# A change to a kernel

A Trainium2 kernel in raw Bass. Each change is traced through the code before it is run; then its result is given, and at the end why.

## The inputs

From the reference program:

~~~python
D_MODEL = 1024
BATCH = 1
SEQ = 128
DEPTH = 2
DEC_BATCH = 1
DEC_SEQ = 256
PAST_LEN = 128
GRID_W = 64
D_FOURIER = 256
N_FOURIER_GROUPS = 4
FOURIER_GROUP_DIM = D_FOURIER // N_FOURIER_GROUPS
NA_HEADS = 8
NA_HEAD_DIM = 64
D_NA = NA_HEADS * NA_HEAD_DIM
NA_MAX_ROWS = 8
NA_COLS = 16
NA_COL_BLOCK = 16
NA_BAND = 32
POOL_WINDOWS = (2, 4, 8, 16)
N_POOL_GROUPS = 4
D_POOL = 256
POOL_GROUP_DIM = D_POOL // N_POOL_GROUPS
D_IN = D_FOURIER + 3 * D_NA + D_POOL
IN_SPLITS = (D_FOURIER, D_FOURIER + D_NA, D_FOURIER + 2 * D_NA, D_FOURIER + 3 * D_NA)
N_BRANCHES = 3
PEER_HEADS = 8
PEER_N_KEYS = 128
PEER_N_EXPERTS = PEER_N_KEYS * PEER_N_KEYS
PEER_D_KEY = 256
PEER_TOPK = 16
TOKEN_BLOCK = 128
DENSE_BLOCK_THRESHOLD = 2048
EPS = 1e-6
NEG_INF = -1e30
kernel_name = "hybrid_dit_fnet_natten_pool_peer_step"
_drawn_inputs = setup_inputs
def setup_inputs(seed: int = 0) -> dict:
    key = jax.random.key(seed)
    ks = jax.random.split(key, 32)
    def nrm(k, shape, scale):
        return jax.random.normal(k, shape, jnp.float32) * scale
    return {
        "x_prompt": nrm(ks[0], (BATCH, SEQ, D_MODEL), 1.0),
        "x_sample": nrm(ks[1], (DEC_BATCH, DEC_SEQ, D_MODEL), 1.0),
        "cache_k": nrm(ks[2], (DEC_BATCH, DEPTH, NA_HEADS, PAST_LEN, NA_HEAD_DIM), 1.0),
        "cache_v": nrm(ks[3], (DEC_BATCH, DEPTH, NA_HEADS, PAST_LEN, NA_HEAD_DIM), 1.0),
        "c": nrm(ks[4], (DEC_BATCH, D_MODEL), 1.0),
        "c_ctx": nrm(ks[5], (D_MODEL,), 1.0),
        "w_ada": nrm(ks[6], (DEPTH, D_MODEL, 6 * D_MODEL), D_MODEL ** -0.5),
        "b_ada": nrm(ks[7], (DEPTH, 6 * D_MODEL), 0.02),
        "g_attn": 1.0 + nrm(ks[8], (DEPTH, D_MODEL), 0.02),
        "g_ffn": 1.0 + nrm(ks[9], (DEPTH, D_MODEL), 0.02),
        "w_in": nrm(ks[10], (DEPTH, D_MODEL, D_IN), D_MODEL ** -0.5),
        "w_fourier": nrm(ks[11], (DEPTH, D_FOURIER, D_MODEL), D_FOURIER ** -0.5),
        "w_pool_grp": nrm(ks[12], (DEPTH, N_POOL_GROUPS, POOL_GROUP_DIM, POOL_GROUP_DIM), POOL_GROUP_DIM ** -0.5),
        "pool_scale": 1.0 + nrm(ks[13], (DEPTH, D_POOL), 0.02),
        "w_pool": nrm(ks[14], (DEPTH, D_POOL, D_MODEL), D_POOL ** -0.5),
        "rel_bias": nrm(ks[15], (DEPTH, NA_HEADS, 2 * NA_MAX_ROWS - 1, 2 * NA_COLS - 1), 0.1),
        "w_attn": nrm(ks[16], (DEPTH, D_NA, D_MODEL), D_NA ** -0.5),
        "w_gate": nrm(ks[17], (DEPTH, D_MODEL, N_BRANCHES * D_MODEL), D_MODEL ** -0.5),
        "b_gate": nrm(ks[18], (DEPTH, N_BRANCHES * D_MODEL), 0.02),
        "w_out": nrm(ks[19], (DEPTH, D_MODEL, D_MODEL), D_MODEL ** -0.5),
        "peer_wq": nrm(ks[20], (DEPTH, D_MODEL, PEER_HEADS * PEER_D_KEY), D_MODEL ** -0.5),
        "peer_keys": nrm(ks[21], (DEPTH, PEER_HEADS, 2, PEER_N_KEYS, PEER_D_KEY // 2), (PEER_D_KEY // 2) ** -0.5),
        "peer_u": nrm(ks[22], (DEPTH, PEER_N_EXPERTS, D_MODEL), D_MODEL ** -0.5),
        "peer_v": nrm(ks[23], (DEPTH, PEER_N_EXPERTS, D_MODEL), PEER_HEADS ** -0.5),
        "g_final": 1.0 + nrm(ks[24], (D_MODEL,), 0.02),
    }
def setup_inputs(seed=0):
    import zlib
    import numpy as np
    out = dict(_drawn_inputs(seed))
    spreads = {}
    factors = {'pool_scale': 3.218, 'rel_bias': 4.103, 'b_gate': 4.513, 'g_final': 7.979, 'g_ffn': 3.432}
    for name, (base, spread) in spreads.items():
        noise = np.random.default_rng([zlib.crc32(name.encode()), seed]).standard_normal(out[name].shape)
        drawn = base * np.exp(spread * noise) if base else spread * noise
        out[name] = __import__('jax').numpy.asarray(drawn.astype(out[name].dtype))
    for name, factor in factors.items():
        out[name] = (out[name] * factor).astype(out[name].dtype)
    return out
~~~

## The kernel

This version passes the check below. Parts that the changes do not touch are left out, as marked.

~~~python
from contextlib import ExitStack
import concourse.bass as bass
from concourse import mybir
from concourse.alu_op_type import AluOpType as ALU
F32 = mybir.dt.float32
F32R = mybir.dt.float32r
U32 = mybir.dt.uint32
ACT = mybir.ActivationFunctionType
AX = mybir.AxisListType.X
P = 128
D = 1024
DEPTH = 2
TB = 3
T = TB * P
KC = D // P
HEADS = 8
DH = 64
GRID = 64
RB = 15 * 31
KEYS = 128
TOPK = 16
EPS = 1e-6
UW = 1024
HB = 512
SLOTS = 4
U_ADA = 0
U_IN = U_ADA + 6 * KC
U_GF = U_IN + 2 * KC
U_WF = U_GF + KC
U_GP = U_WF + 2
U_WP = U_GP + KC
U_GA = U_WP + 2
U_WA = U_GA + KC
U_OUT = U_WA + 4
U_Q = U_OUT + KC
U_PEER = U_Q + 2 * KC
UNITS = U_PEER + 2 * KEYS
PAIRS = UNITS // 2
assert UNITS % SLOTS == 0
C_ADA = 0
C_IN = C_ADA + 12
C_GF = C_IN + 12
C_WF = C_GF + 6
C_GP = C_WF + 6
C_WP = C_GP + 6
C_GA = C_WP + 6
C_WA = C_GA + 6
C_OUT = C_WA + 6
C_Q = C_OUT + 6
C_V = C_Q + 12
ACCS = C_V + 6
assert ACCS % 6 == 0
STEPS = HEADS * TB
X_MOD = 0
X_HT = X_MOD + 8
X_ZT = X_HT + KC
X_FC = X_ZT + 10
X_FP = X_FC + TB
X_PD = X_FP + 2
X_PY = X_PD + 2
X_ATT = X_PY + 2
X_MT = X_ATT + 3 * STEPS
X_H2 = X_MT + KC
X_QT = X_H2 + KC
X_SC = X_QT + 16
X_IT = X_SC + 12
X_G = X_IT + TB
X_U = X_G + T // 4
AUXS = X_U + KEYS
assert AUXS % 2 == 0
GT = 16
GN = 8
GGROUPS = KEYS // GN
BODY = 2 * GN
def att_order():
    order = []
    for i in range(STEPS + 2):
        order.append([(kind, j) for kind, j in (("s", i), ("t", i - 1), ("v", i - 2)) if 0 <= j < STEPS])
    return order
ATT = att_order()
ATT_USE = {}
# ... lines 82 to 84 left out
def build(nc, a, o):
    with ExitStack() as ctx:
        def sb(name, shape, dt=F32):
            return ctx.enter_context(nc.sbuf_tensor(name, shape, dt))
        def sem(name):
            return ctx.enter_context(nc.semaphore(name))
        X = sb("x", [P, TB, D])
        Z = sb("z", [P, TB, 2 * D])
        Zf = Z[:].rearrange("p t n -> p (t n)")
        XN = Zf[:, 0:TB * D].rearrange("p (t n) -> p t n", t=TB)
        HRAW = Zf[:, TB * D:2 * TB * D].rearrange("p (k t) -> p k t", k=KC)
        M = Z[:, :, 0:D]
        GCH = Zf.rearrange("p (s t n) -> p s t n", s=2, n=GN)
        LTh = sb("lt_hi", [P, KC, T], F32R)
        LTl = sb("lt_lo", [P, KC, T], F32R)
        BTh = sb("bt_hi", [P, 8, T], F32R)
        BTl = sb("bt_lo", [P, 8, T], F32R)
        raw = sb("raw", [P, SLOTS, UW])
        whi = sb("whi", [P, SLOTS, UW], F32R)
        wlo = sb("wlo", [P, SLOTS, UW], F32R)
        U = sb("u", [P, 13568])
        def part(at, n, **k):
            v = U[:, at:at + n]
            return v.rearrange(*k["r"][:1], **k["r"][1]) if "r" in k else v
        BADA = part(0, 6 * D)
        MODR = part(6 * D, 6 * D)
        GTB = part(0, TB * D, r=("p (t n) -> p t n", dict(t=TB)))
        ZFT = part(0, 2 * T, r=("p (c t) -> p c t", dict(c=2)))
        ZCS = part(768, TB * 512, r=("p (t c n) -> p t c n", dict(t=TB, c=2)))
        DT = part(2304, 2 * T, r=("p (c t) -> p c t", dict(c=2)))
        XTMP = part(0, 512)
        QT = part(3072, 4 * T, r=("p (c t) -> p c t", dict(c=4)))
        KT = part(4608, 4 * T, r=("p (c t) -> p c t", dict(c=4)))
        BIAS = part(6144, 4096, r=("p (b h n) -> p b h n", dict(b=2, h=HEADS)))
        S = part(10240, 768, r=("p (s n) -> p s n", dict(s=2)))
        PR = part(11008, 768, r=("p (s n) -> p s n", dict(s=2)))
        PT = part(11776, 768, r=("p (s k q) -> p s k q", dict(s=2, k=3)))
        KCT = part(12544, 512, r=("p (c n) -> p c n", dict(c=4)))
        VC = part(13056, 512)
        KEYT = part(0, 16 * KEYS, r=("p (h n) -> p h n", dict(h=16)))
        PQT = part(2048, 16 * T, r=("p (h t) -> p h t", dict(h=16)))
        CAND = part(2048, 2048, r=("p (h a b) -> p h a b", dict(h=HEADS, a=TOPK)))
        OH = part(4096, 2048, r=("p (h k a) -> p h k a", dict(h=HEADS, k=TOPK)))
        STG = part(4096, 4096, r=("p (s g t n) -> p s g t n", dict(s=2, g=GGROUPS, t=GT)))
        GATE2 = part(2048, 2048, r=("p (c n) -> p c n", dict(c=2)))
        SV = part(8192, 256, r=("p (h k) -> p h k", dict(h=16)))
        SI = part(8448, 256, r=("p (h k) -> p h k", dict(h=16))).bitcast(U32)
        SIF = part(8704, 256, r=("p (h q k) -> p h q k", dict(h=HEADS, q=2)))
        TOP = part(8960, 128, r=("p (h k) -> p h k", dict(h=HEADS)))
        POS = part(9088, 128, r=("p (h k) -> p h k", dict(h=HEADS))).bitcast(U32)
        PA = part(9216, 128, r=("p (h k) -> p h k", dict(h=HEADS))).bitcast(U32)
        PB = part(9344, 128, r=("p (h k) -> p h k", dict(h=HEADS))).bitcast(U32)
        PAB = part(9472, 256, r=("p (q h k) -> p q h k", dict(q=2, h=HEADS)))
        SEL = part(9728, 384, r=("p (q h k) -> p q h k", dict(q=3, h=HEADS)))
        SELf = part(9728, 384, r=("p (q m) -> p q m", dict(q=3)))
        SELT = part(10112, 3 * T, r=("p (q t) -> p q t", dict(q=3)))
        HOT = part(11264, 1024, r=("p (s q n) -> p s q n", dict(s=4, q=2)))
        ACTB = part(12288, 768, r=("p (s t) -> p s t", dict(s=2)))
        GFIN = part(0, D)
        ident = sb("ident", [P, P])
        iota = sb("iota", [P, P])
# ... lines 146 to 152 left out
        cond = sb("cond", [P, 2, KC])
# ... lines 154 to 162 left out
        acc = [ctx.enter_context(nc.psum_tensor(f"acc{i}", [P, HB], F32)) for i in range(6)]
        aux = [ctx.enter_context(nc.psum_tensor(f"aux{i}", [P, HB], F32)) for i in range(2)]
        gate_rows = nc.dram_tensor("gate_rows", (2, 2, D), F32, kind="Internal").ap()
        gmat = nc.dram_tensor("gmat", (GGROUPS, P, T * GN), F32, kind="Internal").ap()
        bias_rows = nc.dram_tensor("bias_rows", (DEPTH * HEADS, GRID, RB), F32, kind="Internal").ap()
        toeplitz = nc.dram_tensor("toeplitz", (DEPTH, GRID, HEADS, 7 * GRID), F32, kind="Internal").ap()
        pair_landed = [sem("pair_landed0"), sem("pair_landed1")]
        hi_ready = sem("hi_ready")
        lo_ready = sem("lo_ready")
        unit_used = sem("unit_used")
        acc_done = sem("acc_done")
        acc_free = sem("acc_free")
        aux_done = sem("aux_done")
        aux_free = sem("aux_free")
# ... lines 177 to 180 left out
        toeplitz_stored = sem("toeplitz_stored")
        silu_ready = sem("silu_ready")
        layer_free = sem("layer_free")
        bada_landed = sem("bada_landed")
        cols_landed = sem("cols_landed")
        cond_ready = sem("cond_ready")
        modr_ready = sem("modr_ready")
# ... lines 188 to 219 left out
        hot_ready = sem("hot_ready")
# ... lines 221 to 223 left out
        group_landed = [sem("group_landed0"), sem("group_landed1")]
        act_ready = sem("act_ready")
        w_ready = sem("w_ready")
# ... lines 227 to 229 left out
        NSTG = T // GT
        block = ctx.enter_context(nc.Block())
        def accum(use):
            return acc[use % 6]
        @block.sync
        def _(sp):
            for t, src in ((ident, "ident"), (iota, "iota"), (mask, "mask"), (dft_c, "dft_c"), (dft_p, "dft_p"),
                           (dft_s, "dft_s"), (pool_p, "pool_p"), (pool_s, "pool_s"), (cond, "cond")):
                sp.dma_start(t[:], a[src]).then_inc(const_landed, 16)
            sp.dma_start(X[:, 0, :], a["x_prompt"]).then_inc(x_landed, 16)
            sp.dma_start(X[:, 1:3, :], a["x_sample"].rearrange("(b p) n -> p b n", p=P)).then_inc(x_landed, 16)
            with sp.Fori(0, DEPTH) as l:
                def pairs(u0, u1, source):
                    for i, u in enumerate(range(u0, u1, 2)):
                        q = u // 2
                        sp.wait_ge(lo_ready, l * UNITS + u + 2)
                        sp.dma_start(raw[:, u % SLOTS:u % SLOTS + 2, :], source(i)).then_inc(pair_landed[q % 2], 16)
                def rows(w, n0):
                    v = w[bass.ds(l, 1)].rearrange("o (k s p) n -> p (o k) s n", p=P, s=2)
                    return lambda i: v[:, i, :, n0:n0 + UW]
                sp.wait_ge(layer_free, l + 1)
                sp.dma_start(BADA, a["b_ada"][bass.ds(l, 1)].to_broadcast([P, 6 * D])).then_inc(bada_landed, 16)
                sp.dma_start(gcol[:], a["gcol"][bass.ds(l, 1)].rearrange("o p s k -> (o p) s k")).then_inc(cols_landed, 16)
                sp.dma_start(pscale[:], a["pool_scale"][bass.ds(l, 1)].rearrange("o p s -> (o p) s")).then_inc(cols_landed, 16)
                for g in range(4):
                    sp.dma_start(wpg[64 * (g % 2):64 * (g % 2) + 64, g // 2, 64 * (g % 2):64 * (g % 2) + 64],
                                 a["w_pool_grp"][bass.ds(l, 1), g].rearrange("o c e -> (o c) e")).then_inc(cols_landed, 16)
                for p in range(6):
                    pairs(U_ADA + p * KC, U_ADA + (p + 1) * KC, rows(a["w_ada"], p * D))
                    if p == 3:
                        sp.wait_ge(modr_ready, l * 6 + 3)
                        for s in range(2):
                            sp.dma_start(gate_rows[0, s:s + 1, :], MODR[64 * s:64 * s + 1, 2 * D:3 * D]).then_inc(rows_stored, 16)
                pairs(U_IN, U_IN + 4, rows(a["w_in"], 0))
                sp.wait_ge(modr_ready, l * 6 + 6)
                for s in range(2):
                    sp.dma_start(gate_rows[1, s:s + 1, :], MODR[64 * s:64 * s + 1, 5 * D:6 * D]).then_inc(rows_stored, 16)
# ... lines 267 to 269 left out
                for b in range(2):
                    for r2 in range(2):
                        r = 2 * b + r2
                        sp.dma_start(BIAS[64 * r2:64 * r2 + 64, b],
                                     toeplitz[bass.ds(l, 1), :, :, (3 - r) * GRID:(7 - r) * GRID]
                                     .rearrange("o q h n -> (o q) h n")).then_inc(att_landed, 16)
                sp.dma_start(KCT, a["cache_k"][bass.ds(l, 1)].rearrange("o p c n -> (o p) c n")).then_inc(att_landed, 16)
                sp.dma_start(VC.rearrange("p (h d) -> p h d", h=HEADS),
                             a["cache_v"][bass.ds(l, 1)].rearrange("o h k d -> (o k) h d")).then_inc(att_landed, 16)
                v = a["w_in"][bass.ds(l, 1)].rearrange("o (k s p) n -> p (o k) s n", p=P, s=2)
                pairs(U_IN + 4, U_IN + 8, lambda i: v[:, i + 2, :, 0:UW])
# ... lines 281 to 286 left out
                sp.wait_ge(four_done, l + 1)
                sp.dma_start(GTB, a["b_gate"][bass.ds(l, 1), 0:1, :].to_broadcast([P, TB, D])).then_inc(bgate_landed, 16)
                wg = a["w_gate"][bass.ds(l, 1)].rearrange("o (k s p) n -> p (o k) s n", p=P, s=2)
                pairs(U_GF + 4, U_WF, lambda i: wg[:, i + 2, :, 0:UW])
# ... lines 291 to 297 left out
                sp.wait_ge(gtb_free, l * 3 + 2)
                sp.dma_start(GTB, a["b_gate"][bass.ds(l, 1), 1:2, :].to_broadcast([P, TB, D])).then_inc(bgate_landed, 16)
                pairs(U_GA + 4, U_WA, lambda i: wg[:, i + 2, :, UW:2 * UW])
                pairs(U_WA, U_OUT, rows(a["w_attn"], 0))
                sp.wait_ge(att_done, l + 1)
                for s in range(2):
                    sp.dma_start(Z[:, s, D:2 * D], gate_rows[0, s:s + 1, :].to_broadcast([P, D])).then_inc(gate1_landed, 16)
                pairs(U_OUT, U_Q, rows(a["w_out"], 0))
                pairs(U_Q, U_Q + 4, rows(a["peer_wq"], 0))
                sp.wait_ge(out_done, l + 1)
                sp.dma_start(KEYT, a["keys"][bass.ds(l, 1)].rearrange("o p h n -> (o p) h n")).then_inc(keys_landed, 16)
                wq = a["peer_wq"][bass.ds(l, 1)].rearrange("o (k s p) n -> p (o k) s n", p=P, s=2)
                pairs(U_Q + 4, U_Q + 8, lambda i: wq[:, i + 2, :, 0:UW])
# ... lines 311 to 318 left out
                    sp.wait_ge(stage_stored[s], l * (8 * NSTG) + 8 * NSTG)
                for s in range(2):
                    sp.dma_start(GATE2[:, s, :], gate_rows[1, s:s + 1, :].to_broadcast([P, D])).then_inc(gate2_landed, 16)
                with sp.Fori(0, KEYS // BODY) as i:
                    for k in range(BODY // 2):
                        n = 2 * k
                        if n % GN == 0:
                            s = n // GN
                            sp.wait_ge(w_ready, l * KEYS + i * BODY + n - (GN if s else 0) + 1)
                            sp.dma_start(GCH[:, s].rearrange("p t n -> p (t n)"),
                                         gmat[bass.ds(i * 2 + s, 1)].rearrange("o p n -> (o p) n")).then_inc(group_landed[s], 16)
                        q = U_PEER + 4 * k
                        sp.wait_ge(lo_ready, l * UNITS + i * (2 * BODY) + q + 2)
                        sp.dma_start(raw[:, 0:2, :], a["ut"][bass.ds(l * KEYS + i * BODY + n, 2)].rearrange("s p n -> p s n")).then_inc(pair_landed[0], 16)
                        sp.wait_ge(lo_ready, l * UNITS + i * (2 * BODY) + q + 4)
                        sp.dma_start(raw[:, 2:4, :], a["peer_v"][bass.ds(l * P, P), bass.ds(i * BODY + n, 2), :]).then_inc(pair_landed[1], 16)
            sp.wait_ge(layer_free, DEPTH + 1)
            sp.dma_start(GFIN, a["g_final"].to_broadcast([P, D])).then_inc(gfin_landed, 16)
            sp.wait_ge(y_ready, 1)
            sp.dma_start(o["y_prompt"], X[:, 0, :]).then_inc(y_stored, 16)
# ... lines 339 to 342 left out
        def _(pool):
            pool.sem_inc(lo_ready, SLOTS)
            pool.wait_ge(start_ready, 1)
            def root(n):
                pool.wait_ge(ms_ready, n)
                pool.tensor_tensor(rstd[:], ms[:], nhalf[:], ALU.pow).then_inc(rstd_ready, 1)
            def lo(value, slot):
                pool.wait_ge(hi_ready, value)
                pool.tensor_tensor(wlo[:, slot], raw[:, slot], whi[:, slot].bitcast(F32), ALU.subtract).then_inc(lo_ready, 1)
            with pool.Fori(0, DEPTH) as l:
                root(l * 2 + 1)
                with pool.Fori(0, (U_Q + 4) // 4) as i:
                    for s in range(SLOTS):
                        lo(l * UNITS + i * 4 + s + 1, s)
                root(l * 2 + 2)
                with pool.Fori(0, (UNITS - U_Q - 4) // 4) as i:
                    for s in range(SLOTS):
                        lo(l * UNITS + i * 4 + U_Q + 4 + s + 1, s)
            root(2 * DEPTH + 1)
        @block.scalar
        def _(act):
# ... lines 364 to 367 left out
            for n in range(DEPTH):
                for h in range(HEADS):
                    src = bass.AP(tensor=bias_rows.tensor, offset=(n * HEADS + h) * GRID * RB + 4 * 31 + 15,
                                  ap=[[RB - 1, GRID], [31, 7], [1, GRID]])
                    act.dma_start(toeplitz[n, :, h, :].rearrange("q (r k) -> q r k", r=7), src).then_inc(toeplitz_stored, 16)
            act.wait_ge(const_landed, 16 * 9)
            act.activation(cond[:], cond[:], ACT.Silu).then_inc(silu_ready, 1)
            with act.Fori(0, DEPTH) as l:
                def hi(u):
                    q = u // 2
                    act.wait_ge(pair_landed[q % 2], l * (8 * PAIRS) + 16 * (q // 2 + 1))
                    act.wait_ge(unit_used, l * UNITS + u + 1)
                    act.activation(whi[:, u % SLOTS], raw[:, u % SLOTS], ACT.Copy).then_inc(hi_ready, 1)
                for u in range(0, U_GF):
                    hi(u)
                def exps(i):
                    n = P if i % TB == 0 else T
                    act.wait_ge(s_ready, l * STEPS + i + 1)
                    if i >= 2:
                        act.wait_ge(pt_ready, l * STEPS + i - 1)
                    act.activation(PR[:, i % 2, 0:n], S[:, i % 2, 0:n], ACT.Exp, bias=nmax[:, i % 2:i % 2 + 1],
                                   accum_out=rsum[:, i % 2:i % 2 + 1]).then_inc(p_ready, 1)
                def sigmoid(g):
                    for t in range(TB):
                        act.wait_ge(gate_sum, l * 9 + 3 * g + t + 1)
                        act.activation(GTB[:, t], GTB[:, t], ACT.Sigmoid).then_inc(gate_ready, 1)
# ... lines 394 to 403 left out
                for t in range(TB):
                    act.wait_ge(top_ready, l * TB + t + 1)
                    act.activation(SEL[:, 2], SEL[:, 2], ACT.Exp).then_inc(exp_ready, 1)
                def stages(g, first):
                    for s in range(2):
                        if not first:
                            act.wait_ge(stage_stored[s], l * (8 * NSTG) + g * 16)
                        for j in range(4):
                            use = X_G + 4 * s + j
                            act.wait_ge(aux_done, l * AUXS + g * 8 + use + 1)
                            act.activation(STG[:, s, :, 4 * j:4 * j + 4, :].rearrange("p g t n -> p t g n"),
                                           aux[use % 2][:].rearrange("p (t g n) -> p t g n", t=4, n=GN), ACT.Copy)\
                               .then_inc(aux_free, 1)
                        act.drain().then_inc(stage_ready, 1)
                stages(0, True)
                with act.Fori(1, NSTG // 2) as g:
                    stages(g, False)
                with act.Fori(0, KEYS // 2) as k:
                    for j in range(4):
                        act.wait_ge(pair_landed[j // 2], l * (8 * PAIRS) + k * 16 + (4 * U_PEER + 16))
                        act.wait_ge(unit_used, l * UNITS + k * 4 + U_PEER + j + 1)
                        act.activation(whi[:, j], raw[:, j], ACT.Copy).then_inc(hi_ready, 1)
                    for j in range(2):
                        use = X_U + j
                        act.wait_ge(aux_done, l * AUXS + k * 2 + use + 1)
                        act.wait_ge(w_ready, l * KEYS + k * 2 + j + 1)
                        act.activation(ACTB[:, j], aux[use % 2][:, 0:T], ACT.Gelu_apprx_tanh).then_inc(act_ready, 1)
                        act.wait_ge(act_ready, l * KEYS + k * 2 + j + 1)
                        act.sem_inc(aux_free, 1)
        @block.tensor
        def _(pe):
            pe.sem_inc(unit_used, SLOTS)
            pe.wait_ge(const_landed, 16 * 9)
            with pe.Fori(0, DEPTH) as l:
                def unit(u, lt, chunk, use, first, last):
                    pe.wait_ge(lo_ready, l * UNITS + u + 1 + SLOTS)
                    s = u % SLOTS
                    for t in range(TB):
# ... lines 442 to 448 left out
                                               start=first and n == 0, stop=last and n == 2)
                                if last and n == 2:
                                    mm.then_inc(acc_done, 1)
                    pe.drain().then_inc(unit_used, 1)
                def bank(use):
                    pe.wait_ge(aux_free, l * AUXS + use + 1)
                    return aux[use % 2]
                pe.wait_ge(cond_ready, l + 1)
                for p in range(6):
                    for k in range(KC):
                        u = U_ADA + p * KC + k
                        pe.wait_ge(lo_ready, l * UNITS + u + 1 + SLOTS)
                        for h in range(2):
                            use = C_ADA + 2 * p + h
                            if k == 0:
                                pe.wait_ge(acc_free, l * ACCS + use + 1)
                            for n, (x, w) in enumerate(((LTh, whi), (LTh, wlo), (LTl, whi))):
                                mm = pe.matmul(accum(use)[:], x[:, k, 0:P], w[:, u % SLOTS, h * HB:(h + 1) * HB],
                                               start=(k == 0 and n == 0), stop=(k == KC - 1 and n == 2))
                            if k == KC - 1:
                                mm.then_inc(acc_done, 1)
                        pe.drain().then_inc(unit_used, 1)
                pe.wait_ge(modr_ready, l * 6 + 6)
                for n, p in enumerate((0, 1, 3, 4)):
                    for q in range(2):
                        b = bank(X_MOD + 2 * n + q)
                        for j in range(4):
                            at = p * D + (4 * q + j) * P
                            mm = pe.transpose(b[:, j * P:(j + 1) * P], MODR[:, at:at + P], ident[:])
                        mm.then_inc(aux_done, 1)
                def turn(src, base):
                    for k in range(KC):
                        b = bank(base + k)
                        for t in range(TB):
                            mm = pe.transpose(b[:, t * P:(t + 1) * P], src[:, t, k * P:(k + 1) * P], ident[:])
                        mm.then_inc(aux_done, 1)
                pe.wait_ge(xn_ready, l * 2 + 1)
                turn(XN, X_HT)
# ... lines 487 to 574 left out
                for k in range(16):
                    b = bank(X_QT + k)
                    for t in range(TB):
                        mm = pe.transpose(b[:, t * P:(t + 1) * P], Z[:, t, k * P:(k + 1) * P], ident[:])
                    mm.then_inc(aux_done, 1)
                pe.wait_ge(pqt_ready, l + 1)
                pe.wait_ge(keys_landed, l * 16 + 16)
                for t in range(TB):
                    for q in range(4):
                        b = bank(X_SC + 4 * t + q)
                        for j in range(4):
                            mm = pe.matmul(b[:, j * P:(j + 1) * P], PQT[:, 4 * q + j, t * P:(t + 1) * P], KEYT[:, 4 * q + j, :],
                                           start=True, stop=True)
                        mm.then_inc(aux_done, 1)
                for t in range(TB):
                    pe.wait_ge(sel_ready, l * TB + t + 1)
                    b = bank(X_IT + t)
                    for q in range(3):
                        mm = pe.transpose(b[:, q * P:(q + 1) * P], SELf[:, q, :], ident[:])
                    mm.then_inc(aux_done, 1)
                with pe.Fori(0, T // GT) as g:
                    for j in range(GT):
                        use = X_G + j // 4
                        if j % 4 == 0:
                            pe.wait_ge(aux_free, l * AUXS + g * (GT // 4) + use + 1)
                        pe.wait_ge(hot_ready, l * T + g * GT + j + 1)
                        mm = pe.matmul(aux[use % 2][:, (j % 4) * P:(j % 4 + 1) * P], HOT[:, j % 4, 0, :], HOT[:, j % 4, 1, :],
                                       start=True, stop=True)
                        if j % 4 == 3:
                            mm.then_inc(aux_done, 1)
                for b in range(6):
                    pe.wait_ge(acc_free, l * ACCS + C_V + b + 1)
                def experts(k, first, last):
                    for j in range(2):
                        pe.wait_ge(lo_ready, l * UNITS + k * 4 + U_PEER + j + 1 + SLOTS)
                        pe.wait_ge(aux_free, l * AUXS + k * 2 + X_U + j + 1)
                        b = aux[(X_U + j) % 2]
                        for c in range(KC):
                            for n, (w, x) in enumerate(((whi, LTh), (whi, LTl), (wlo, LTh))):
                                mm = pe.matmul(b[:, 0:T], w[:, j, c * P:(c + 1) * P], x[:, c, :],
                                               start=(c == 0 and n == 0), stop=(c == KC - 1 and n == 2))
                        mm.then_inc(aux_done, 1)
                        pe.drain().then_inc(unit_used, 1)
                    for j in range(2):
                        pe.wait_ge(lo_ready, l * UNITS + k * 4 + U_PEER + 2 + j + 1 + SLOTS)
                        pe.wait_ge(w_ready, l * KEYS + k * 2 + j + 1 + 2)
                        for t in range(TB):
                            wh, wl = (x[:, j, t * P:(t + 1) * P] for x in (BTh, BTl))
                            for n, (x, w) in enumerate(((wh, whi), (wh, wlo), (wl, whi))):
                                for h in range(2):
                                    mm = pe.matmul(accum(C_V + 2 * t + h)[:], x, w[:, 2 + j, h * HB:(h + 1) * HB],
                                                   start=(first and j == 0 and n == 0), stop=(last and j == 1 and n == 2),
                                                   skip_group_check=True)
                                    if last and j == 1 and n == 2:
                                        mm.then_inc(acc_done, 1)
                        pe.drain().then_inc(unit_used, 1)
                experts(0, True, False)
                with pe.Fori(1, KEYS // 2 - 1) as k:
                    experts(k, False, False)
                experts(KEYS // 2 - 1, False, True)
        @block.vector
        def _(dve):
# ... lines 637 to 639 left out
            dve.sem_inc(acc_free, 6)
            dve.sem_inc(aux_free, 2)
            dve.sem_inc(layer_free, 1)
            dve.sem_inc(w_ready, 2)
            dve.wait_ge(const_landed, 16 * 9)
            dve.wait_ge(x_landed, 32)
            dve.wait_ge(silu_ready, 1)
            def mean_square():
                for t in range(TB):
                    dve.tensor_tensor_reduce(XN[:, t], X[:, t], X[:, t], 1.0, 0.0, ALU.mult, ALU.add, ms[:, t:t + 1])
                dve.drain()
                dve.tensor_scalar(ms[:], ms[:], 1.0 / D, EPS, ALU.mult, ALU.add).then_inc(ms_ready, 1)
            def normalise(n):
                dve.wait_ge(rstd_ready, n)
                for t in range(TB):
                    dve.tensor_scalar(XN[:, t], X[:, t], rstd[:, t:t + 1], None, ALU.mult)
            with dve.Fori(0, DEPTH) as l:
                def bank(use):
                    dve.wait_ge(aux_done, l * AUXS + use + 1)
                    return aux[use % 2]
                def accu(use):
                    dve.wait_ge(acc_done, l * ACCS + use + 1)
                    return accum(use)
                def split(h, lo, src):
                    dve.tensor_copy(h, src)
                    dve.drain()
                    return dve.tensor_tensor(lo, src, h.bitcast(F32), ALU.subtract)
                for s in range(2):
                    src = cond[:, s, :].rearrange("p (k o) -> p k o", o=1).to_broadcast([P, KC, 64])
                    h, lo = (x[:, :, 64 * s:64 * s + 64] for x in (LTh, LTl))
                    split(h, lo, src)
                dve.drain().then_inc(cond_ready, 1)
                mean_square()
                dve.wait_ge(bada_landed, l * 16 + 16)
# ... lines 674 to 681 left out
                for n in range(4):
                    for q in range(2):
                        b = bank(X_MOD + 2 * n + q)
                        dve.tensor_copy(modc[:, n, :, 4 * q:4 * q + 4],
                                        b[:].rearrange("p (k s c) -> p s k c", k=4, s=2)[:, :, :, 0]).then_inc(aux_free, 1)
                dve.drain().then_inc(mods_done, 1)
                dve.wait_ge(cols_landed, l * 96 + 96)
# ... lines 689 to 693 left out
                def modulated(base, n):
                    for k in range(KC):
                        b = bank(base + k)
                        for s, (c0, c1) in enumerate(((0, P), (P, T))):
                            x = dve.tensor_scalar(HRAW[:, k, c0:c1], b[:, c0:c1], modc[:, 2 * n + 1, s, k:k + 1],
                                                  modc[:, 2 * n, s, k:k + 1], ALU.mult, ALU.add)
                        x.then_inc(aux_free, 1)
                    dve.drain()
                    split(LTh[:], LTl[:], HRAW[:])
                    dve.drain().then_inc(ht_ready, 1)
# ... lines 704 to 756 left out
                def probabilities(i):
                    s, n = i % 2, P if i % TB == 0 else T
                    dve.wait_ge(p_ready, l * STEPS + i + 1)
                    dve.reciprocal(rsum[:, s:s + 1], rsum[:, s:s + 1])
                    dve.drain()
                    dve.tensor_scalar(PR[:, s, 0:n], PR[:, s, 0:n], rsum[:, s:s + 1], None, ALU.mult).then_inc(pn_ready, 1)
                def gate(n, use):
                    dve.wait_ge(bgate_landed, l * 48 + 16 * (n + 1))
                    for t in range(TB):
                        for h in range(2):
                            g = GTB[:, t, h * HB:(h + 1) * HB]
                            dve.tensor_tensor(g, g, accu(use + 2 * t + h)[:], ALU.add).then_inc(acc_free, 1)
                        dve.drain().then_inc(gate_sum, 1)
# ... lines 770 to 799 left out
                def residual(use, gates):
                    for t in range(TB):
                        for h in range(2):
                            at = slice(h * HB, (h + 1) * HB)
                            dve.tensor_tensor(XTMP, accu(use + 2 * t + h)[:], gates[:, min(t, 1), at], ALU.mult).then_inc(acc_free, 1)
                            dve.drain()
                            dve.tensor_tensor(X[:, t, at], X[:, t, at], XTMP, ALU.add)
                            dve.drain()
# ... lines 808 to 827 left out
                def top16(rows):
                    for r in range(2):
                        for v, m, i in rows:
                            dve.max(m[:, 8 * r:8 * r + 8], v)
                        dve.drain()
                        for v, m, i in rows:
                            dve.max_index(i[:, 8 * r:8 * r + 8], m[:, 8 * r:8 * r + 8], v)
                        if r == 0:
                            dve.drain()
                            for v, m, i in rows:
                                dve.match_replace(v, m[:, 0:8], v, -3.0e38)
                            dve.drain()
                for t in range(TB):
# ... lines 841 to 878 left out
                    b = bank(X_IT + t)
                    dve.tensor_copy(SELT[:, :, t * P:(t + 1) * P], b[:, 0:3 * P].rearrange("p (q t) -> p q t", q=3)).then_inc(aux_free, 1)
                    dve.drain().then_inc(selt_ready, 1)
                with dve.Fori(0, T // 4) as g:
                    for j in range(4):
                        dve.wait_ge(aux_done, l * AUXS + g + X_G)
                        i1, i2, gg = (SELT[:, q, bass.ds(g * 4 + j, 1)] for q in range(3))
                        dve.tensor_scalar(HOT[:, j, 0, :], iota[:], i1, gg, ALU.is_equal, ALU.mult)
                        dve.tensor_scalar(HOT[:, j, 1, :], iota[:], i2, None, ALU.is_equal)
                        dve.drain().then_inc(hot_ready, 1)
                with dve.Fori(0, KEYS // BODY) as i:
                    for n in range(BODY):
                        j, s = n % 2, n // GN
                        if n % GN == 0:
                            dve.wait_ge(group_landed[s], l * (8 * GGROUPS) + i * 16 + 16)
                        dve.wait_ge(act_ready, l * KEYS + i * BODY + n + 1)
                        dve.tensor_tensor(ACTB[:, j], ACTB[:, j], GCH[:, s, :, n % GN], ALU.mult)
                        dve.drain()
                        dve.wait_ge(unit_used, l * UNITS + i * (2 * BODY) + U_PEER + 4 * (n // 2) - 2 + j + 1 + SLOTS)
                        split(BTh[:, j], BTl[:, j], ACTB[:, j]).then_inc(w_ready, 1)
                dve.wait_ge(gate2_landed, l * 32 + 32)
                residual(C_V, GATE2)
# ... lines 901 to 908 left out
def _constants():
    import numpy as np
    ident = np.eye(P, dtype=np.float32)
    iota = np.tile(np.arange(P, dtype=np.float32), (P, 1))
# ... lines 913 to 916 left out
    def dft(n):
        angle = 2 * np.pi * (np.outer(np.arange(n), np.arange(n)) % n) / n
        return np.cos(angle) / np.sqrt(n), np.sin(angle) / np.sqrt(n)
# ... lines 920 to 928 left out
    def pool(n):
        out = np.zeros((n, 4, n))
        for g, w in enumerate((2, 4, 8, 16)):
            for t in range(n):
                a, b = max(t - w // 2, 0), min(t + w // 2, n)
                out[a:b, g, t] = 1.0 / (b - a)
                out[t, g, t] -= 1.0
        return out
# ... lines 937 to 940 left out
_OUTS = {"y_prompt": (128, D), "y_sample": (256, D), "new_k": (DEPTH, HEADS, 128, DH), "new_v": (DEPTH, HEADS, 128, DH)}
def kernel(**inputs):
# ... lines 943 to 963 left out
    a = {k: nc.dram_tensor("in_" + k, v.shape, F32, kind="ExternalInput").ap() for k, v in arrays.items()}
    o = {k: nc.dram_tensor("out_" + k, shape, F32, kind="ExternalOutput").ap() for k, shape in _OUTS.items()}
# ... lines 966 to 970 left out
~~~

## The check

Each version is built for the chip and then run in the instruction-level simulator with its race detector on. The run must end, and the outputs must be finite and agree with the reference within bounds. A version can fail by a data race, a semaphore race, a deadlock, NaN or inf, wrong values, a read of memory that it has not written, or a refusal by the build. The simulator fills memory that was never written with NaN and refuses most reads of bytes that still belong to an earlier tile.

## Change 1, to the kernel above

~~~diff
--- before.py
+++ after.py
@@ -23,8 +23,7 @@
 UW = 1024
 HB = 512
 SLOTS = 4
-U_ADA = 0
-U_IN = U_ADA + 6 * KC
+U_IN = 0
 U_GF = U_IN + 2 * KC
 U_WF = U_GF + KC
 U_GP = U_WF + 2
@@ -36,6 +35,7 @@
 U_PEER = U_Q + 2 * KC
 UNITS = U_PEER + 2 * KEYS
 PAIRS = UNITS // 2
+USED = U_PEER + KEYS
 assert UNITS % SLOTS == 0
 C_ADA = 0
 C_IN = C_ADA + 12
@@ -108,6 +108,7 @@
             return v.rearrange(*k["r"][:1], **k["r"][1]) if "r" in k else v
         BADA = part(0, 6 * D)
         MODR = part(6 * D, 6 * D)
+        CB = part(12 * D, KC * P, r=("p (k c) -> p k c", dict(k=KC)))
         GTB = part(0, TB * D, r=("p (t n) -> p t n", dict(t=TB)))
         ZFT = part(0, 2 * T, r=("p (c t) -> p c t", dict(c=2)))
         ZCS = part(768, TB * 512, r=("p (t c n) -> p t c n", dict(t=TB, c=2)))
@@ -138,8 +139,8 @@
         SEL = part(9728, 384, r=("p (q h k) -> p q h k", dict(q=3, h=HEADS)))
         SELf = part(9728, 384, r=("p (q m) -> p q m", dict(q=3)))
         SELT = part(10112, 3 * T, r=("p (q t) -> p q t", dict(q=3)))
-        HOT = part(11264, 1024, r=("p (s q n) -> p s q n", dict(s=4, q=2)))
-        ACTB = part(12288, 768, r=("p (s t) -> p s t", dict(s=2)))
+        HOT = part(11264, 2048, r=("p (s q n) -> p s q n", dict(s=8, q=2)))
+        ACTB = part(4096, 768, r=("p (s t) -> p s t", dict(s=2)))
         GFIN = part(0, D)
         ident = sb("ident", [P, P])
         iota = sb("iota", [P, P])
@@ -181,6 +182,8 @@
         toeplitz_stored = sem("toeplitz_stored")
         silu_ready = sem("silu_ready")
         layer_free = sem("layer_free")
+        ada_landed = [sem("ada_landed0"), sem("ada_landed1")]
+        ada_used = sem("ada_used")
         bada_landed = sem("bada_landed")
         cols_landed = sem("cols_landed")
         cond_ready = sem("cond_ready")
@@ -255,11 +258,19 @@
                     sp.dma_start(wpg[64 * (g % 2):64 * (g % 2) + 64, g // 2, 64 * (g % 2):64 * (g % 2) + 64],
                                  a["w_pool_grp"][bass.ds(l, 1), g].rearrange("o c e -> (o c) e")).then_inc(cols_landed, 16)
                 for p in range(6):
-                    pairs(U_ADA + p * KC, U_ADA + (p + 1) * KC, rows(a["w_ada"], p * D))
+                    source = rows(a["w_ada"], p * D)
+                    for i in range(KC // 2):
+                        n = p * (KC // 2) + i
+                        if n < 2:
+                            sp.wait_ge(lo_ready, l * UNITS + SLOTS)
+                        else:
+                            sp.wait_ge(ada_used, l * 6 * KC + 2 * n - 2)
+                        sp.dma_start(raw[:, 2 * (n % 2):2 * (n % 2) + 2, :], source(i)).then_inc(ada_landed[n % 2], 16)
                     if p == 3:
                         sp.wait_ge(modr_ready, l * 6 + 3)
                         for s in range(2):
                             sp.dma_start(gate_rows[0, s:s + 1, :], MODR[64 * s:64 * s + 1, 2 * D:3 * D]).then_inc(rows_stored, 16)
+                sp.wait_ge(ada_used, l * 6 * KC + 6 * KC)
                 pairs(U_IN, U_IN + 4, rows(a["w_in"], 0))
                 sp.wait_ge(modr_ready, l * 6 + 6)
                 for s in range(2):
@@ -319,19 +330,26 @@
                     sp.wait_ge(stage_stored[s], l * (8 * NSTG) + 8 * NSTG)
                 for s in range(2):
                     sp.dma_start(GATE2[:, s, :], gate_rows[1, s:s + 1, :].to_broadcast([P, D])).then_inc(gate2_landed, 16)
-                with sp.Fori(0, KEYS // BODY) as i:
+                def group(g, s, used):
+                    sp.wait_ge(w_ready, l * KEYS + used + GN + 1)
+                    sp.dma_start(GCH[:, s].rearrange("p t n -> p (t n)"),
+                                 gmat[bass.ds(g, 1)].rearrange("o p n -> (o p) n")).then_inc(group_landed[s], 16)
+                def experts(i, last):
                     for k in range(BODY // 2):
                         n = 2 * k
-                        if n % GN == 0:
-                            s = n // GN
-                            sp.wait_ge(w_ready, l * KEYS + i * BODY + n - (GN if s else 0) + 1)
-                            sp.dma_start(GCH[:, s].rearrange("p t n -> p (t n)"),
-                                         gmat[bass.ds(i * 2 + s, 1)].rearrange("o p n -> (o p) n")).then_inc(group_landed[s], 16)
                         q = U_PEER + 4 * k
                         sp.wait_ge(lo_ready, l * UNITS + i * (2 * BODY) + q + 2)
                         sp.dma_start(raw[:, 0:2, :], a["ut"][bass.ds(l * KEYS + i * BODY + n, 2)].rearrange("s p n -> p s n")).then_inc(pair_landed[0], 16)
                         sp.wait_ge(lo_ready, l * UNITS + i * (2 * BODY) + q + 4)
                         sp.dma_start(raw[:, 2:4, :], a["peer_v"][bass.ds(l * P, P), bass.ds(i * BODY + n, 2), :]).then_inc(pair_landed[1], 16)
+                        if n == GN // 2:
+                            group(i * 2 + 1, 1, i * BODY)
+                        if n == BODY - GN // 2 and not last:
+                            group(i * 2 + 2, 0, i * BODY + GN)
+                group(0, 0, 0)
+                with sp.Fori(0, KEYS // BODY - 1) as i:
+                    experts(i, False)
+                experts(KEYS // BODY - 1, True)
             sp.wait_ge(layer_free, DEPTH + 1)
             sp.dma_start(GFIN, a["g_final"].to_broadcast([P, D])).then_inc(gfin_landed, 16)
             sp.wait_ge(y_ready, 1)
@@ -376,9 +394,9 @@
                 def hi(u):
                     q = u // 2
                     act.wait_ge(pair_landed[q % 2], l * (8 * PAIRS) + 16 * (q // 2 + 1))
-                    act.wait_ge(unit_used, l * UNITS + u + 1)
+                    act.wait_ge(unit_used, l * USED + max(u + 1, 3))
                     act.activation(whi[:, u % SLOTS], raw[:, u % SLOTS], ACT.Copy).then_inc(hi_ready, 1)
-                for u in range(0, U_GF):
+                for u in range(U_IN, U_GF):
                     hi(u)
                 def exps(i):
                     n = P if i % TB == 0 else T
@@ -421,12 +439,15 @@
                 with act.Fori(0, KEYS // 2) as k:
                     for j in range(4):
                         act.wait_ge(pair_landed[j // 2], l * (8 * PAIRS) + k * 16 + (4 * U_PEER + 16))
-                        act.wait_ge(unit_used, l * UNITS + k * 4 + U_PEER + j + 1)
+                        if j < 2:
+                            act.wait_ge(aux_done, l * AUXS + k * 2 + X_U + j - 1)
+                        else:
+                            act.wait_ge(unit_used, l * USED + k * 2 + U_PEER + j - 3 + SLOTS)
                         act.activation(whi[:, j], raw[:, j], ACT.Copy).then_inc(hi_ready, 1)
                     for j in range(2):
                         use = X_U + j
                         act.wait_ge(aux_done, l * AUXS + k * 2 + use + 1)
-                        act.wait_ge(w_ready, l * KEYS + k * 2 + j + 1)
+                        act.wait_ge(w_ready, l * KEYS + k * 2 + j - 1 + GN + 1)
                         act.activation(ACTB[:, j], aux[use % 2][:, 0:T], ACT.Gelu_apprx_tanh).then_inc(act_ready, 1)
                         act.wait_ge(act_ready, l * KEYS + k * 2 + j + 1)
                         act.sem_inc(aux_free, 1)
@@ -449,25 +470,26 @@
                                                start=first and n == 0, stop=last and n == 2)
                                 if last and n == 2:
                                     mm.then_inc(acc_done, 1)
-                    pe.drain().then_inc(unit_used, 1)
+                    (pe.drain() if last else mm).then_inc(unit_used, 1)
                 def bank(use):
                     pe.wait_ge(aux_free, l * AUXS + use + 1)
                     return aux[use % 2]
                 pe.wait_ge(cond_ready, l + 1)
                 for p in range(6):
                     for k in range(KC):
-                        u = U_ADA + p * KC + k
-                        pe.wait_ge(lo_ready, l * UNITS + u + 1 + SLOTS)
+                        n = p * KC + k
+                        q = n // 2
+                        if k % 2 == 0:
+                            pe.wait_ge(ada_landed[q % 2], l * (8 * 24) + 16 * (q // 2 + 1))
                         for h in range(2):
                             use = C_ADA + 2 * p + h
                             if k == 0:
                                 pe.wait_ge(acc_free, l * ACCS + use + 1)
-                            for n, (x, w) in enumerate(((LTh, whi), (LTh, wlo), (LTl, whi))):
-                                mm = pe.matmul(accum(use)[:], x[:, k, 0:P], w[:, u % SLOTS, h * HB:(h + 1) * HB],
-                                               start=(k == 0 and n == 0), stop=(k == KC - 1 and n == 2))
+                            mm = pe.matmul(accum(use)[:], CB[:, k, :], raw[:, n % SLOTS, h * HB:(h + 1) * HB],
+                                           start=(k == 0), stop=(k == KC - 1))
                             if k == KC - 1:
                                 mm.then_inc(acc_done, 1)
-                        pe.drain().then_inc(unit_used, 1)
+                        (mm if k < KC - 1 else pe.drain()).then_inc(ada_used, 1)
                 pe.wait_ge(modr_ready, l * 6 + 6)
                 for n, p in enumerate((0, 1, 3, 4)):
                     for q in range(2):
@@ -597,8 +619,8 @@
                         use = X_G + j // 4
                         if j % 4 == 0:
                             pe.wait_ge(aux_free, l * AUXS + g * (GT // 4) + use + 1)
-                        pe.wait_ge(hot_ready, l * T + g * GT + j + 1)
-                        mm = pe.matmul(aux[use % 2][:, (j % 4) * P:(j % 4 + 1) * P], HOT[:, j % 4, 0, :], HOT[:, j % 4, 1, :],
+                            pe.wait_ge(hot_ready, l * (T // 4) + g * (GT // 4) + j // 4 + 1)
+                        mm = pe.matmul(aux[use % 2][:, (j % 4) * P:(j % 4 + 1) * P], HOT[:, j % 8, 0, :], HOT[:, j % 8, 1, :],
                                        start=True, stop=True)
                         if j % 4 == 3:
                             mm.then_inc(aux_done, 1)
@@ -614,10 +636,9 @@
                                 mm = pe.matmul(b[:, 0:T], w[:, j, c * P:(c + 1) * P], x[:, c, :],
                                                start=(c == 0 and n == 0), stop=(c == KC - 1 and n == 2))
                         mm.then_inc(aux_done, 1)
-                        pe.drain().then_inc(unit_used, 1)
                     for j in range(2):
                         pe.wait_ge(lo_ready, l * UNITS + k * 4 + U_PEER + 2 + j + 1 + SLOTS)
-                        pe.wait_ge(w_ready, l * KEYS + k * 2 + j + 1 + 2)
+                        pe.wait_ge(w_ready, l * KEYS + k * 2 + j + 1 + GN + 1)
                         for t in range(TB):
                             wh, wl = (x[:, j, t * P:(t + 1) * P] for x in (BTh, BTl))
                             for n, (x, w) in enumerate(((wh, whi), (wh, wlo), (wl, whi))):
@@ -627,7 +648,7 @@
                                                    skip_group_check=True)
                                     if last and j == 1 and n == 2:
                                         mm.then_inc(acc_done, 1)
-                        pe.drain().then_inc(unit_used, 1)
+                        (pe.drain() if last and j == 1 else mm).then_inc(unit_used, 1)
                 experts(0, True, False)
                 with pe.Fori(1, KEYS // 2 - 1) as k:
                     experts(k, False, False)
@@ -640,7 +661,7 @@
             dve.sem_inc(acc_free, 6)
             dve.sem_inc(aux_free, 2)
             dve.sem_inc(layer_free, 1)
-            dve.sem_inc(w_ready, 2)
+            dve.sem_inc(w_ready, GN + 1)
             dve.wait_ge(const_landed, 16 * 9)
             dve.wait_ge(x_landed, 32)
             dve.wait_ge(silu_ready, 1)
@@ -665,9 +686,8 @@
                     dve.drain()
                     return dve.tensor_tensor(lo, src, h.bitcast(F32), ALU.subtract)
                 for s in range(2):
-                    src = cond[:, s, :].rearrange("p (k o) -> p k o", o=1).to_broadcast([P, KC, 64])
-                    h, lo = (x[:, :, 64 * s:64 * s + 64] for x in (LTh, LTl))
-                    split(h, lo, src)
+                    dve.tensor_copy(CB[:, :, 64 * s:64 * s + 64],
+                                    cond[:, s, :].rearrange("p (k o) -> p k o", o=1).to_broadcast([P, KC, 64]))
                 dve.drain().then_inc(cond_ready, 1)
                 mean_square()
                 dve.wait_ge(bada_landed, l * 16 + 16)
@@ -879,13 +899,15 @@
                     b = bank(X_IT + t)
                     dve.tensor_copy(SELT[:, :, t * P:(t + 1) * P], b[:, 0:3 * P].rearrange("p (q t) -> p q t", q=3)).then_inc(aux_free, 1)
                     dve.drain().then_inc(selt_ready, 1)
-                with dve.Fori(0, T // 4) as g:
-                    for j in range(4):
-                        dve.wait_ge(aux_done, l * AUXS + g + X_G)
-                        i1, i2, gg = (SELT[:, q, bass.ds(g * 4 + j, 1)] for q in range(3))
-                        dve.tensor_scalar(HOT[:, j, 0, :], iota[:], i1, gg, ALU.is_equal, ALU.mult)
-                        dve.tensor_scalar(HOT[:, j, 1, :], iota[:], i2, None, ALU.is_equal)
-                        dve.drain().then_inc(hot_ready, 1)
+                with dve.Fori(0, T // GT) as g:
+                    for j in range(GT):
+                        if j % 4 == 0:
+                            dve.wait_ge(aux_done, l * AUXS + g * (GT // 4) + X_G + j // 4 - 1)
+                        i1, i2, gg = (SELT[:, q, bass.ds(g * GT + j, 1)] for q in range(3))
+                        dve.tensor_scalar(HOT[:, j % 8, 0, :], iota[:], i1, gg, ALU.is_equal, ALU.mult)
+                        dve.tensor_scalar(HOT[:, j % 8, 1, :], iota[:], i2, None, ALU.is_equal)
+                        if j % 4 == 3:
+                            dve.drain().then_inc(hot_ready, 1)
                 with dve.Fori(0, KEYS // BODY) as i:
                     for n in range(BODY):
                         j, s = n % 2, n // GN
@@ -894,7 +916,7 @@
                         dve.wait_ge(act_ready, l * KEYS + i * BODY + n + 1)
                         dve.tensor_tensor(ACTB[:, j], ACTB[:, j], GCH[:, s, :, n % GN], ALU.mult)
                         dve.drain()
-                        dve.wait_ge(unit_used, l * UNITS + i * (2 * BODY) + U_PEER + 4 * (n // 2) - 2 + j + 1 + SLOTS)
+                        dve.wait_ge(unit_used, l * USED + i * BODY + U_PEER + n - 1 + SLOTS)
                         split(BTh[:, j], BTl[:, j], ACTB[:, j]).then_inc(w_ready, 1)
                 dve.wait_ge(gate2_landed, l * 32 + 32)
                 residual(C_V, GATE2)
~~~

### Trace

1. The hunks, in the diff's order.
 - Constants: `U_ADA` goes, `U_IN = 0`, `USED = U_PEER + KEYS`.
 - U layout: new `CB` at 12288 (1024 words); `HOT` doubles to 8 slots; `ACTB` moves to 4096.
 - New semaphores `ada_landed[2]` and `ada_used`.
 - SP: ada weights load into `raw` under the new semaphores; the expert loop is split, with `group()` prefetching `GCH`.
 - ACT: `hi` waits on `l * USED`; expert `hi` waits on `aux_done` or `unit_used`; the gelu wait changes.
 - PE: `mm` replaces several drains; ada matmuls read `CB` and `raw` directly; `hot_ready` counts batches; U units no longer count in `unit_used`.
 - DVE: `w_ready` starts at GN+1; `CB` is copied; the HOT loop is batched; the BT wait is recounted.

2. Constants. U_IN=0, U_GF=16, U_WF=24, U_GP=26, U_WP=34, U_GA=36, U_WA=44, U_OUT=48, U_Q=56, U_PEER=72, UNITS=328, PAIRS=164, USED=200. 328 % 4 = 0. The Pool loops make (56+4)/4=15 and 268/4=67 trips, 328 units in all. The shift of 48 units is 24 pairs, so slot and pair parity stay. ACT's `4 * U_PEER + 16` is 304: 18 pairs per parity precede, 288, plus 16. The counts agree.

3. U layout. MODR ends at 12288; CB covers 12288 to 13312, inside 13568. HOT covers 11264 to 13312; SELT ends at 11264. GATE2 ends at 4096, where ACTB (4096 to 4864) starts. No tensor grows, so no space sum is needed.

4. Does anything still use CB when its bytes are rewritten? KCT (12544) is loaded after `sp.wait_ge(modr_ready, l * 6 + 6)`, which follows the last ada matmul through `acc_done`. In layer 1 DVE writes CB over the old HOT, whose PE reads precede the `acc_done` values that `residual(C_V, GATE2)` waited for. HOT over KCT and VC comes long after attention. These orders hold.

5. Can gelu write ACTB while a store still reads STG (4096 to 8192)? ACT reaches gelu only after `pair_landed[0]` for the first expert pair. SP issues that pair after `sp.wait_ge(stage_stored[s], l * (8 * NSTG) + 8 * NSTG)` for both s; 12 stores of 16 per s make 192 = 8*24. The stores have finished. In layer 1 BADA overwrites ACTB only after `layer_free`. Closed.

6. The ada loads. Pair n refills the slots of pair n-2 and waits for `ada_used` at 2n-2, exactly the units 0 to 2n-3. n=2 waits 2; n=23 waits 44. The first two wait `lo_ready` at l*UNITS+4, meaning that every lo of the layer before is done, and each lo followed its hi. So `raw` is free of both ACT and Pool.
 PE waits `l * 192 + 16 * (q // 2 + 1)`: 12 pairs per parity, 192 per layer. Pair n+2 on the same semaphore starts only after pair n was used, so partial DMA increments from two DMAs cannot mix, the hazard that the Trainium skill's DMA page describes. Slot n % 4 equals 2*(q%2)+n%2, matching the DMA's target. `pairs(U_IN, ...)` waits for 48 first.

7. Ada arithmetic and legality. CB and raw are both F32 in SBUF, out is 512 F32 in one bank, with start at k=0 and stop at k=7. CB holds cond for s=0 in columns 0 to 63 and s=1 in 64 to 127, so MODR rows 0 and 64 are as before. DVE writes CB and drains into `cond_ready` before PE reads. Every byte of it is written.

8. Is `mm.then_inc` a sound replacement for a drain? The Trainium skill's TensorE page says MATMULs start and complete in program order and that an increment on the last one is sound. The h=0 and earlier matmuls are therefore covered. Where `mm` already carries `acc_done`, the code uses `pe.drain()`: `if last`, `last and j == 1`, `k == KC - 1`. No `mm` gains a second increment there. `unit`'s inner loop is partly left out; its printed tail ends on an `mm`.

9. `hi(u)` for layer start: base 4. For u=4, wait 5: unit 0 done. For u=0 in layer 1, wait 203: all of layer 0 but one unit is used; the one left is the last V in slot 3. U slots 0 and 1 and V slot 2 are finished by PE order. u=2 waits 203 and slot 2's V is done; u=3 waits 204. Closed.

10. Expert `hi`. For j<2, U unit (k-1, j) signals `aux_done` X_U+2(k-1)+j+1 = X_U+2k+j-1, the waited value. At k=0 the wait is at X_U-1, long after the Q units that used slots 0 and 1. For j>=2, V (k-1, j-2) brings `unit_used` to 4+72+2(k-1)+j-2+1 = 2k+j+75; the wait is 2k+72+j-3+4 = 2k+j+73.

11. Step 10's first sum needs redoing: 4+72+2k-2+j-2+1 = 2k+j+73, equal to the wait. k=0, j=2 gives 75, units 0 to 70 used, slot 2 being unit 70. k=63, j=3 gives 202, that is V unit e=125. Pool's `wlo` write follows `hi_ready`, so it inherits this.

12. ACTB and BT. With e=2k+j, gelu waits 2k+j+8 of `w_ready`; from base 9, experts through e-2 give e+8. Equal. PE waits e+10, which includes expert e. DVE's BT wait is 72+e+3; V of e-2 gives 4+72+e-1 = 75+e. Equal. e=0 asks 75 and e=1 asks 76, both met by non-expert units. Layer totals are 128 and 200.

13. GCH prefetch. `group(2i+1, 1, 16i)` needs experts through 16i-1: the last readers of slot 1. `group(2i+2, 0, 16i+8)` needs through 16i+7: the last readers of slot 0. The reads are ordered because `w_ready` rides on the split after DVE's drain. Group 0 waits l*128+9, all of the previous layer. The last `experts(7, True)` issues group 15 only, so 8 per slot, 128 = 8*GGROUPS.

14. Can SP stall the chain? At n=4 SP has loaded experts through 16i+5 and waits for 16i-1, whose group (2i-1) was issued at n=4 of the trip before. At n=12 it waits for 16i+7, with pairs through 16i+13 loaded and group 2i present. Expert 16i+8's group was issued at n=4, before the n=12 loads that depend on V of earlier experts. Those loads need V of experts 16i+8 and 16i+9, whose group is then in flight. Next trip, expert 16i+16 needs group 2i+2, issued at n=12. No cycle.

15. HOT batches. Batch b = 4g+j//4 reuses batch b-2's slots and waits `aux_done` X_G+b-1, which batch b-2 produces. PE waits batch b+1 of `hot_ready`, 96 per layer, raised by a drain covering all four pairs. b=95 waits X_G+94. Two batches can be built ahead, so no deadlock.

16. Weighing. Every recounted wait matches the last reader or writer exactly. The riskiest access is gelu's write into ACTB over STG, closed by the `stage_stored` waits ahead of the first expert pair. Any use of the old counts in left-out lines cannot be judged. The forecast is that the version passes.

Verdict before the run: it passes the check (chance of passing: 87 in 100).

### Result

The version failed with a semaphore race.

~~~text
SemaphoreRace: DVE (I-5355) increments semaphore 108:aux_free from 380 to 381 and is not ordered after PE (I-2100)'s wait for it >= 380, which can be met by Activation (I-1876) (incremented it to 380) and also by this update: on hardware the wait may pass after either.
~~~

## Trying a fix

`AUXS` is 378 and `aux_free` starts at 2, so Activation's last `act.sem_inc(aux_free, 1)` of layer 0 makes 380. PE's wait for 380 is layer 1's `bank(X_MOD + 1)`; DVE's increment to 381 frees bank `X_MOD`. That bank needs only 379, so DVE can increment while Activation's last increment is pending, and 379 plus DVE's one also gives 380. `act_ready` precedes that `sem_inc`, so it does not order it. Formerly the ada units passed through `hi`, behind Activation's last `sem_inc`, on to PE and DVE; the change's `ada_landed` path skips Activation. A repair must put all of Activation's increments before DVE's first. One PE wait for both banks ahead of the transposes does so; the other printed `aux_free` hand-overs keep their order.

~~~diff
--- before.py
+++ after.py
@@ -492,4 +492,5 @@
                         (mm if k < KC - 1 else pe.drain()).then_inc(ada_used, 1)
                 pe.wait_ge(modr_ready, l * 6 + 6)
+                pe.wait_ge(aux_free, l * AUXS + X_MOD + 2)
                 for n, p in enumerate((0, 1, 3, 4)):
                     for q in range(2):
~~~

The new wait asks 2 in layer 0, met by the initial `sem_inc`, and 380 in layer 1, met by Activation alone. DVE's increment to 381 needs `aux_done` from transposes behind that wait, so it follows every counted increment, also those counted by the later wait in `bank(X_MOD + 1)`. Activation's last increment needs nothing of layer 1, so no deadlock arises. The remaining risk is a second fault hidden by this one, perhaps in left-out lines. Chance of passing: 88 in 100.

The patched version passed the check.

The run confirms that the added wait removes the race; the patched version was not run on a chip. The patch cures the fault, since DVE's release now follows Activation's last increment. It gives up only PE's start on bank `X_MOD` before the other bank is free. "met by Activation alone" holds only of the last increment, to 380: the count also includes the initial 2 and earlier DVE releases. "A repair must" is too strong: with one semaphore for each bank, DVE's first increment and Activation's last would fall on different semaphores and need no order.

## Why change 1 failed

The rule behind the message: an increment that a wait for at least a count does not count, but that can also meet it, must be ordered after that wait or after the increments that the wait counts. Before the change, `pe.wait_ge(lo_ready, l * UNITS + u + 1 + SLOTS)` in the ada loop protected these lines without naming `aux_free`.

On a chip only the checker objects: both banks' gelu reads ended before DVE passed `act_ready`, and a late increment only makes PE wait longer (not run).

The trace in hindsight. No step visited `aux_free` across the layer boundary. Step 6 went through the new ada path and showed that `raw` is free, but listed nothing else that went with the removed wait on `lo_ready`. It was assumed that this wait guarded only the weights; it also kept PE and DVE of layer 1 behind ACT's program order. The printed lines showed it: `act.sem_inc(aux_free, 1)` is ACT's last act of a layer, and DVE's one direct wait on ACT in the expert loop is `act_ready`.

Step 16's "Every recounted wait matches" covers `unit_used`, `ada_used`, `lo_ready`, `w_ready`, `aux_done`, `hot_ready` and the DMA counts; the `aux_free` waits were never recounted. Their totals do match, and the patched version leaves them as they were, so a recount alone would not have shown who meets the wait. The sum 2k+j+75 in step 10 was wrong and step 11 put it right. The counts in steps 9, 12, 13 and 15 hold.

To carry over. When a change takes a stage off another engine's path, check each semaphore that several engines increment, also across the loop boundary: the removed wait may have been the only thing that ordered one engine's increment before another's, as here the trailing increment of one trip before the first of the next.
